# A change to a kernel

A Trainium2 kernel in Tile. Each change is traced through the code before it is run; then its result is given, and at the end why.

## The inputs

From the reference program:

~~~python
D_MODEL = 1024
BATCH = 1
SEQ = 1024
DEPTH = 2
DEC_BATCH = 1
DEC_SEQ = 64
PAST_LEN = 512
CHUNK = 64
PLE_DIM = 256
EPS = 1e-6
NEG_INF = -1e30
Q_BLOCK = 128
MLA_HEADS = 8
MLA_NOPE = 64
MLA_ROPE = 32
MLA_V = 64
MLA_Q_RANK = 256
MLA_KV_RANK = 128
MLA_WIDTH = MLA_HEADS * MLA_V
ROPE_THETA = 10000.0
POOL_WINDOWS = (2, 4, 8, 16)
POOL_GROUP_DIM = 64
POOL_WIDTH = 4 * POOL_GROUP_DIM
POOL_HIST = 15
CA_HEADS = 4
CA_HEAD_DIM = 64
CA_WIDTH = CA_HEADS * CA_HEAD_DIM
CA_LEFT_CHUNKS = 8
CA_WINDOW = CA_LEFT_CHUNKS * CHUNK
CA_MAX_REL = 128
N_BRANCH = 3
IN_SIZES = (MLA_Q_RANK, MLA_KV_RANK + MLA_ROPE, MLA_WIDTH, POOL_WIDTH, POOL_WIDTH, 3 * CA_WIDTH, CA_WIDTH, N_BRANCH * D_MODEL)
IN_TOTAL = MLA_Q_RANK + MLA_KV_RANK + MLA_ROPE + MLA_WIDTH + 2 * POOL_WIDTH + 4 * CA_WIDTH + N_BRANCH * D_MODEL
kernel_name = "hybrid_stream_mla_pool_chunkattn_step"
~~~

The reference program's inputs, by name, type and shape:

~~~text
x_prompt: float32 [1, 1024, 1024]
x_sample: float32 [1, 64, 1024]
cache_mla_ckv: float32 [2, 1, 512, 128]
cache_mla_krope: float32 [2, 1, 512, 32]
cache_ca_k: float32 [2, 1, 512, 4, 64]
cache_ca_v: float32 [2, 1, 512, 4, 64]
state_pool: float32 [2, 1, 15, 256]
p_prompt: float32 [2, 1, 1024, 256]
p_sample: float32 [2, 1, 64, 256]
norm_in: float32 [2, 1024]
w_in: float32 [2, 1024, 5536]
mla_q_norm: float32 [2, 256]
mla_w_uq: float32 [2, 256, 768]
mla_kv_norm: float32 [2, 128]
mla_w_ukv: float32 [2, 128, 1024]
mla_qn_nope: float32 [2, 64]
mla_qn_rope: float32 [2, 32]
mla_kn_nope: float32 [2, 64]
mla_kn_rope: float32 [2, 32]
w_o_mla: float32 [2, 512, 1024]
pool_w: float32 [2, 4, 64, 64]
pool_scale: float32 [2, 256]
w_o_pool: float32 [2, 256, 1024]
ca_qn: float32 [2, 64]
ca_kn: float32 [2, 64]
ca_rel_bias: float32 [2, 4, 257]
w_o_ca: float32 [2, 256, 1024]
w_out: float32 [2, 1024, 1024]
ple_norm: float32 [2, 1024]
w_ple_gate: float32 [2, 1024, 1024]
w_ple_proj: float32 [2, 256, 1024]
~~~

## The kernel

This version passes the check below. Parts that the changes do not touch are left out, as marked.

~~~python
from contextlib import ExitStack
import numpy as np
import concourse.bacc as bacc
import concourse.bass as bass
import concourse.tile as tile
from concourse import mybir
from concourse.bass_utils import run_bass_kernel_spmd
F32 = mybir.dt.float32
F32R = mybir.dt.float32r
BF16 = mybir.dt.bfloat16
AF = mybir.ActivationFunctionType
ALU = mybir.AluOpType
AX = mybir.AxisListType
PSUM = bass.MemoryType.PSUM
DRAM = bass.MemoryType.DRAM
L = 2
T = 1088
H = T // 2
C = H // 2
KT = 1600
EPS = 1e-6
NEG = -1e30
Z_HQ, Z_CKV, Z_KR, Z_QC, Z_KC, Z_VC, Z_UB = 0, 2, 3, 4, 6, 8, 10
Z_GA, Z_GB, Z_GC, Z_MIX = 12, 16, 18, 20
NZ = 44
W_ORDER = (0, 4, 1, 5, 2, 6, 3, 7, 8, 9) + tuple(range(10, 22))
# ... lines 27 to 32 stand in the diff
    def __init__(self, src, out, begin=None, mid=None):
        self.src, self.out, self.begin, self.mid = src, out, begin, mid
class K:
    def __init__(self, nc, tc, d):
        self.nc, self.tc, self.d = nc, tc, d
        self.tasks = []
    @staticmethod
    def raw(ap):
        return ap.bitcast(F32) if ap.dtype == F32R else ap
# ... lines 42 to 48 stand in the diff
                return
            try:
# ... lines 51 to 56 stand in the diff
    def hi(self, out, src, e="a"):
        nc = self.nc
        if e == "a":
            nc.scalar.copy(out, src)
        elif e == "v":
            nc.vector.tensor_copy(out, src)
        else:
            nc.gpsimd.tensor_scalar(out, src, 1.0, 1.0, op0=ALU.mult, op1=ALU.mult)
    def lo(self, out, src, hi, e="v"):
        (self.nc.vector if e == "v" else self.nc.gpsimd).tensor_sub(out, src, hi)
    def split(self, src, hi, lo, eh="a", el="v"):
        self.hi(hi, src, eh)
        self.lo(lo, src, hi, el)
    def mm3(self, ps, wh, wl, xh, xl, first=True, last=True):
        mm = self.nc.tensor.matmul
        mm(ps, lhsT=wh, rhs=xh, start=first, stop=False)
        mm(ps, lhsT=wh, rhs=xl, start=False, stop=False)
        mm(ps, lhsT=wl, rhs=xh, start=False, stop=last)
    def pool(self, name, side="left", bufs=1, **kw):
        return self.tc.tile_pool(name=name, bufs=bufs, side=side, reuse_waits="tile", **kw)
    def setup(self, es):
        tc, nc, d = self.tc, self.nc, self.d
        c = es.enter_context(tc.tile_pool(name="const", bufs=1))
        dp = es.enter_context(tc.tile_pool(name="scratch", bufs=1, space=DRAM))
        self.pg = es.enter_context(tc.tile_pool(name="pg", bufs=2, space=PSUM))
        self.pn = es.enter_context(tc.tile_pool(name="pn", bufs=2, space=PSUM))
        self.po = es.enter_context(tc.tile_pool(name="po", bufs=2, space=PSUM))
        self.sw = c.tile([128, NS], F32, name="sw")
        self.ld(self.sw, d["sw"])
        self.gn, self.gh = [], []
        for l in range(L):
            g = c.tile([128, NG], F32, name=f"gn{l}")
            self.ld(g, d["gains"][l])
            gh = c.tile([128, NG], F32, name=f"gh{l}")
            nc.vector.tensor_scalar(gh, g, -0.5, None, op0=ALU.mult)
            nc.vector.tensor_scalar(gh[:, G_CQ:G_CQ + 1], g[:, G_CQ:G_CQ + 1], -0.0625, None, op0=ALU.mult)
            self.gn.append(g)
            self.gh.append(gh)
# ... lines 95 to 98 left out
        self.cp = es.enter_context(tc.tile_pool(name="chain", bufs=3))
# ... lines 100 to 115 left out
        self.cq_d = f("cq", [2, 2, 128, T], F32R)
        self.ck_d = f("ck", [2, 128, KT], F32R)
        self.kr_d = f("kr", [2, 32, KT], F32R)
        self.q_d = f("q", [8, 2, 96, T], F32R)
        self.k_d = f("k", [4, 2, 128, KT], F32R)
        self.qc_d = f("qc", [2, 2, 128, T], F32R)
        self.kc_d = f("kc", [2, 2, 128, KT], F32R)
        self.vc_d = f("vc", [128, 13, 4, 128], F32R)
# ... lines 124 to 128 left out
    def rstd(self, sqs, col, ng, dst, w=T):
        nc = self.nc
        nb = (w + 127) // 128
        n = nb * ng
        ps = self.pn.tile([128, 512], F32, tag="n", name="ms")
        for b in range(nb):
            c0 = min(b * 128, w - 128)
            for i, sq in enumerate(sqs):
                nc.tensor.matmul(ps[:, b * ng:(b + 1) * ng], lhsT=sq[:, c0:c0 + 128], rhs=self.sw[:, col:col + ng],
                                 start=i == 0, stop=i == len(sqs) - 1)
        yield
        ch = self.cp.tile([128, 3, 32], F32, tag="chain", name="chain")
        r0, a, r = (ch[:, i, :n] for i in range(3))
        nc.scalar.activation(r0, ps[:, :n], AF.Abs_reciprocal_sqrt, bias=self.eps)
        nc.vector.tensor_mul(a, r0, r0)
        nc.vector.scalar_tensor_tensor(a, ps[:, :n], EPS, a, op0=ALU.add, op1=ALU.mult)
        nc.vector.scalar_tensor_tensor(r, a, 3.0, r0, op0=ALU.subtract, op1=ALU.mult)
        yield
        pt = self.pn.tile([128, 512], F32, tag="n", name="rT")
        nc.tensor.transpose(pt[:n, :128], r, self.ident)
        rt = self.cp.tile([32, 128], F32, tag="rt", name="rt")
        nc.vector.tensor_copy(rt[:n], pt[:n, :128])
        rd = self.dp.tile([ng, w], F32, name=f"rd{self.nr}")
        self.nr += 1
        m = nb - 1
        self.ld(rd[:, :m * 128].rearrange("g (b c) -> b g c", c=128), rt[:m * ng])
        self.ld(rd[:, m * 128:], rt[m * ng:n, m * 128 - (w - 128):])
        for g in range(ng):
            p = 128 // ng
            self.ld(dst[g * p:(g + 1) * p], rd[g:g + 1].to_broadcast([p, w]))
        yield
    def bop_tiles(self, pool):
        self.bop = {n: tuple(pool.tile([128, 4, H], F32R, name=f"{n}{s}") for s in "hl") for n in BOPS}
    def operand(self, n, f, kbs, eh, el):
        nc = self.nc
        for i, kb in enumerate(kbs):
            b11, b12, b21, b22 = f[kb]
            src = {"B11": b11, "T1": b12, "T2": b22, "B21": b21, "B22": b22, "T3": b11, "T4": b21}[n]
# ... lines 167 to 172 left out
            h, lo = self.bop[n]
            self.split(src, h[:, kb], lo[:, kb], eh[i % len(eh)], el[i % len(el)])
# ... lines 175 to 186 left out
    def quarters(a, b):
        return a[:, :H], a[:, H:], b[:, :H], b[:, H:]
    def gemm_pools(self, es):
        self.wp = es.enter_context(self.pool("wp", self.G))
    def gemm(self, pairs):
        nc, wp = self.nc, self.wp
        raw, wop, tmp = {}, {}, {}
        N = len(pairs)
        LA = 2
        def load(p, kh):
            if p < N:
                r = wp.tile([128, 4, 256], F32, tag="wraw", name="wraw", bufs=self.nraw)
                self.ld(r, pairs[p].src(kh))
                raw[p, kh] = r
        def prep(i):
# ... lines 202 to 204 left out
            a11, a21 = raw[p, 0][:, :, :128], raw[p, 0][:, :, 128:]
            a12, a22 = raw[p, 1][:, :, :128], raw[p, 1][:, :, 128:]
# ... lines 207 to 211 left out
            if n == "S2":
                t("S1", "S1", a21, a22, nc.vector.tensor_add)
                src = t("S2", "S2", tmp["S1"], a11, nc.vector.tensor_sub)
            elif n == "S3":
                src = t("S3", "S3", a11, a21, nc.vector.tensor_sub)
            elif n == "S4":
                src = t("S4", "S3", a12, tmp["S2"], nc.vector.tensor_sub)
            elif n == "S1":
                src = tmp["S1"]
            else:
                src = {"A11": a11, "A12": a12, "A22": a22}[n]
            hl = wp.tile([128, 2, 4, 128], F32R, tag="wop", name="wop", bufs=3)
            self.split(src, hl[:, 0], hl[:, 1], "a", "g" if j in (2, 4, 5) else "v")
# ... lines 225 to 233 left out
        for p, pair in enumerate(pairs):
# ... lines 235 to 238 left out
            for j in range(7):
                hl = wop.pop(p * 7 + j)
                bh, bl = self.bop[BOPS[j]]
                ps = self.pg.tile([128, 2, 512], F32, tag="g", name="g")
# ... lines 243 to 275 left out
    def half(t, ti):
        return t[:, ti * H:(ti + 1) * H].rearrange("p (a c) -> p a c", a=2)
# ... lines 278 to 325 left out
    def w_pairs(self, l, begin):
        nc, d = self.nc, self.d
        gh, zd = self.gh[l], self.z_d[l]
# ... lines 329 to 337 left out
            return S["sp"].tile([128, T], dt, tag=tag, name=name)
        def store_hl(t, dsts, rows=slice(0, 128)):
            h, lo = tmp("hi", "zh", F32R), tmp("lo", "zl", F32R)
# ... lines 341 to 344 left out
        def norm(tiles, col, ng, gcol, dst):
            sqs = []
            for i, t in enumerate(tiles):
                sq = tmp("sq" if i == 0 else "r", "sq")
# ... lines 349 to 372 left out
        ptok, stok = slice(0, 1024), slice(1024, T)
        def keydst(dt, rows=slice(0, 128)):
            return [(dt[0][rows, :1024], dt[1][rows, :1024], ptok), (dt[0][rows, 1536:], dt[1][rows, 1536:], stok)]
        def values(j, t):
            for b0, nb in ((0, 4), (4, 4), (12, 1)):
                ps = self.pn.tile([128, 4, 128], F32, tag="n", name="vt")
                for b in range(nb):
                    c0 = 960 if b0 == 12 else (b0 + b) * 128
                    nc.tensor.transpose(ps[:, b], t[:, c0:c0 + 128], self.ident)
                yield
                h = tmp("hi", "vh", F32R)[:, :1024].rearrange("p (b h c) -> p b h c", b=4, h=2)
                p0 = 64 if b0 == 12 else 0
                if p0:
                    nc.gpsimd.memset(h[:64, :nb].bitcast(F32), 0.0)
                src = ps[p0:, :nb].rearrange("p b (h c) -> p b h c", h=2)
                self.split(src, h[p0:, :nb, :, :64], h[p0:, :nb, :, 64:])
                self.st(self.vc_d[l][:, b0:b0 + nb, 2 * j:2 * j + 2], h[:, :nb])
                yield
        def caches():
            for j in range(2):
                t = tmp("sq", "kcache")
                self.ld(t[:, :512], d["cak_c"][l, j])
                yield
                h, lo = tmp("hi", "zh", F32R), tmp("lo", "zl", F32R)
                self.split(t[:, :512], h[:, :512], lo[:, :512], "a", "g")
                self.st(self.kc_d[l][j, 0][:, 1024:1536], h[:, :512])
                self.st(self.kc_d[l][j, 1][:, 1024:1536], lo[:, :512])
                yield
            t = tmp("sq", "ckvcache")
# ... lines 402 to 404 left out
            h, lo = tmp("hi", "zh", F32R), tmp("lo", "zl", F32R)
            self.split(t[:, :512], h[:, :512], lo[:, :512], "a", "g")
            self.split(t[64:96, 512:1024], h[64:96, 512:1024], lo[64:96, 512:1024], "a", "g")
            for i, x in enumerate((h, lo)):
# ... lines 409 to 411 left out
            t = tmp("sq", "vcache")[:, :1024].rearrange("p (b h c) -> p b h c", b=4, h=4)
            self.ld(t, d["cav_c"][l])
            yield
            for i in range(2):
                h = tmp("hi", "vh", F32R)[:, :1024].rearrange("p (b h c) -> p b h c", b=2, h=4)
                self.split(t[:, 2 * i:2 * i + 2], h[..., :64], h[..., 64:], "a", "g")
                self.st(self.vc_d[l][:, 8 + 2 * i:10 + 2 * i], h)
                yield
        def done(k):
            a, b = z.pop(k), z.pop(k + 1)
            if k == Z_HQ:
                def dst(i, t):
                    store_hl(t, [(self.cq_d[l][0, i], self.cq_d[l][1, i], slice(0, T))])
                self.tasks.append(norm([a, b], S_256, 1, G_Q, dst))
            elif k == Z_CKV:
# ... lines 427 to 429 left out
                def dst2(i, t):
                    self.st(d["krope"][l], t[64:96])
                    store_hl(t, keydst(self.kr_d[l], slice(0, 32)), slice(64, 96))
                self.tasks.append(norm([a], S_128, 1, G_KV, dst1))
                self.tasks.append(norm([b], S_QH, 2, G_KR, dst2))
            elif k in (Z_QC, Z_KC):
                for j, t in enumerate((a, b)):
                    def dst(_, t, j=j):
# ... lines 438 to 440 left out
                        else:
                            store_hl(t, [(self.qc_d[l][j, 0], self.qc_d[l][j, 1], slice(0, T))])
                    self.tasks.append(norm([t], S_64, 2, G_CQ if k == Z_QC else G_CK, dst))
            else:
                for j, t in enumerate((a, b)):
                    if k == Z_VC:
                        self.st(d["cav"][l][j], t)
                        self.tasks.append(values(j, t))
                    else:
                        self.st(zd[k + j], t)
        def out(k, mi, ti, op, ps, sb):
            m = k + mi
            if m not in z:
                z[m] = S["sp"].tile([128, T], F32, tag="z", name="z", bufs=4)
            o = self.half(z[m], ti)
            nc.vector.tensor_tensor(o, sb, ps, op=op)
            nc.gpsimd.tensor_mul(o, o, self.half(self.r, ti))
# ... lines 458 to 463 left out
            if (mi, ti) == (0, 1):
                done(k)
        def pair(i, p):
            return Pair(lambda kh: d["win"][l, p, kh], lambda *a: out(2 * p, *a), start if i == 0 else None,
                        lambda j: self.fill(2))
        return [pair(i, p) for i, p in enumerate(W_ORDER)], lambda: S["es"].close()
    def finish(self, xo, x, m, ti, l, gcol):
        c = slice(ti * H, ti * H + H)
        self.st(xo[m][:, c], x[m][:, c])
        self.sumsq(x[m], (m, ti) in ((0, 0), (4, 1)), ti)
        self.late.append(lambda e="g": self.gain(x[m][:, c], l, gcol, m, e))
    def gains(self, j):
        while len(self.late) > (2 if j < 6 else 3):
# ... lines 477 to 480 left out
    def out_pairs(self, l):
# ... lines 482 to 489 left out
        def out(p, mi, ti, op, ps, sb):
            o = self.half(x[p + 4 * mi], ti)
# ... lines 492 to 494 left out
            self.finish(self.xa_d[l], x, p + 4 * mi, ti, l, G_PLE)
# ... lines 496 to 501 left out
    def ple_pairs(self, l):
# ... lines 503 to 506 left out
        def new(src):
            t = self.xp.tile([128, T], F32, tag="x", name="x", bufs=8)
            self.ld(t, src)
# ... lines 510 to 516 left out
        def out(p, mi, ti, op, ps, sb):
# ... lines 518 to 520 left out
            nc.vector.tensor_mul(t, t, self.half(self.r, ti))
            nc.scalar.activation(t, t, AF.Sigmoid)
            g, o = self.half(pp[m], ti), self.half(x[m], ti)
            nc.vector.tensor_mul(g, g, t)
            nc.gpsimd.tensor_add(o, o, g)
            if last:
                self.st(xo[m][:, ti * H:(ti + 1) * H], x[m][:, ti * H:(ti + 1) * H])
            else:
                self.finish(xo, x, m, ti, l + 1, G_IN)
# ... lines 530 to 549 left out
        return [Pair(lambda kh, p=p: d["wpg"][l, p, kh], lambda *a, p=p: out(p, *a), lambda p=p: begin(p),
                     mid if p == 3 else None) for p in range(4)], next_begin
    def attention(self, units, look=2):
        pv = []
        n = len(units)
        for i in range(n + look + 1):
            t = units[i - look] if look <= i < n + look else None
# ... lines 557 to 563 stand in the diff
                t.transposes(0)
            if i < n:
                units[i].exp()
            if t:
                t.transposes(4)
# ... lines 569 to 597 stand in the diff
        def norm():
            nc.vector.reciprocal(st[:, 3:4], st[:, 2:3])
            nc.gpsimd.tensor_scalar(u.p[:, :n], u.p[:, :n], st[:, 3:4], 1.0, op0=ALU.mult, op1=ALU.mult)
        u.norm = norm
    def unit(self, u, blocks, n, grp, qb, v, o, r0):
# ... lines 603 to 608 stand in the diff
            if samp:
                u.end()
        u.weigh = weigh
    def transp(self, p, bb, cols, grp, samp, half):
        if not bb:
            return
        nc = self.nc
        w = 64 if samp else 128
        o = 0 if samp else 128 * half
        ps = self.pn.tile([128, 4, 128], F32, tag="n", name="pT")
        for j, c0 in enumerate(cols):
            nc.tensor.transpose(ps[:, j], p[:, c0:c0 + 128], self.ident)
        for b in bb:
            if b // 4 not in grp:
                grp[b // 4] = self.sp.tile([128, 4, 2, 256], F32R, tag="PT", name="PT", bufs=4)
            grp.setdefault("have", {}).setdefault(b, set()).add(half)
        j = 0
        while j < len(bb):
            m = min(len(bb) - j, 4 - bb[j] % 4)
            t = grp[bb[j] // 4][:, bb[j] % 4:bb[j] % 4 + m]
            self.split(ps[:, j:j + m, 128 - w:], t[:, :, 0, o:o + w], t[:, :, 1, o:o + w], "a", "v")
            j += m
    def weigh(self, grp, v, o, r0, c0, w):
        nc = self.nc
        have = grp["have"]
        if w == 256:
            for b, hs in have.items():
                if len(hs) == 1:
                    z = 128 * (1 - next(iter(hs)))
                    nc.gpsimd.memset(grp[b // 4][:, b % 4, :, z:z + 128].bitcast(F32), 0.0)
        ps = self.po.tile([128, 512], F32, tag="o", name="pv")
        bl = sorted(have)
        for i, b in enumerate(bl):
            t = grp[b // 4]
# ... lines 643 to 647 left out
        nc.vector.tensor_add(o[r0:r0 + 64, c0:c0 + w], ps[:64, :w], t[:64, :w])
    def gated(self, l, o, gate, i):
        g = self.sp.tile([128, T], F32, tag="gate", name="gate", bufs=1)
# ... lines 651 to 654 left out
    def ca_units(self, l):
        nc, d, sp = self.nc, self.d, self.sp
        hd, ot, vt = {}, {}, {}
        def load(h):
            if h > 3:
                return self.mla_load(0)
            r, j = slice(64 * (h % 2), 64 * (h % 2) + 64), h // 2
# ... lines 662 to 678 stand in the diff
        def unit(h, qb, grp):
            u = Unit()
            samp = qb == 8
            blocks = list(range(8, 13)) if samp else list(range(max(0, qb - 4), qb + 1))
            n = 576 if samp else 128 * len(blocks)
            nb = 2 if n > 512 else 1
            w = n // nb
            k0 = 1024 if samp else 128 * blocks[0]
            q0 = 960 if samp else 128 * qb
            def o():
                if h // 2 not in ot:
                    ot[h // 2] = sp.tile([128, T], F32, tag="o", name="o", bufs=2)
                return ot[h // 2]
            def end():
                if h % 2:
# ... lines 694 to 700 stand in the diff
                        load(0)
                    load(h + 1)
                q, k1, k2, bp, bs = hd[h]
                ps = self.pg.tile([128, 2, 512], F32, tag="g", name="S")
                for kk in (k1, k2):
# ... lines 706 to 712 stand in the diff
                                               op0=ALU.add, scale=1.0, scalar=-3e38, op1=ALU.max, accum_out=st[:, 0:1])
                self.softmax(u, s[:, :n], n, 0, st, 1.0)
            u.scores = scores
            return u
        units = []
        for h in range(4):
            grp = None
            for qb in range(9):
                if qb % 2 == 0:
                    grp = {}
                units.append(unit(h, qb, grp))
        return units
    def mla_load(self, h):
        if h > 7:
            return
        l, sp = self.l, self.sp
        while self.ready["k"] <= h // 2 or self.ready["q"] <= h:
            self.fill()
        j, i = h // 2, h % 2
        t = []
        for n, (a, tag) in enumerate(((T, "Q0"), (T, "Q1"), (KT, "K0"), (KT, "K1"))):
            x = sp.tile([128, a], F32R, tag=tag, name=tag)
            if n < 2:
                self.ld(x[0:96], self.q_d[l][h, n])
            else:
# ... lines 738 to 767 stand in the diff
        scale = float(np.float32(96.0) ** np.float32(-0.5))
        self.l = l
        ot = {}
        class Unit:
            pass
        def unit(h, qb, grp):
            u = Unit()
            samp = qb == 8
            blocks = list(range(8, 13)) if samp else list(range(qb + 1))
            n = 576 if samp else 128 * len(blocks)
            nb = 2 if n > 512 else 1
            w = n // nb
            k0 = 1024 if samp else 0
            q0 = 960 if samp else 128 * qb
            def o():
                if h // 2 not in ot:
                    ot[h // 2] = sp.tile([128, T], F32, tag="o", name="o", bufs=2)
                return ot[h // 2]
            def end():
                if h % 2:
                    j = h // 2
# ... lines 789 to 798 stand in the diff
                ps = self.pg.tile([128, 2, 512], F32, tag="g", name="S")
                ww = max(w, 256)
                for i, (q, k) in enumerate(((qh, kh), (qh, kl), (ql, kh))):
                    for c in range(nb):
                        nc.tensor.matmul(ps[:, c, :ww], lhsT=q[0:96, q0:q0 + 128], rhs=k[0:96, k0 + c * w:k0 + c * w + ww],
                                         start=i == 0, stop=i == 2 and (samp or c < nb - 1))
                if not samp:
                    nc.tensor.matmul(ps[:, nb - 1, w - 64:w], lhsT=self.mq, rhs=self.mk, start=False, stop=True)
                st = sp.tile([128, 4], F32, tag="st", name="st", bufs=4)
                pv = ps[:, :nb, :w]
                nc.vector.tensor_reduce(st[:, 0:1], pv, axis=AX.XY, op=ALU.max)
                self.softmax(u, pv, n, nb, st, scale)
            u.scores = scores
            return u
        units = []
        for h in range(8):
            grp = None
            for qb in range(9):
                if qb % 2 == 0:
                    grp = {}
                units.append(unit(h, qb, grp))
# ... lines 820 to 825 stand in the diff
            s2 = es.enter_context(self.pool("s2e", self.B, 2))
            yield from self.ple_proj(l, s2)
        while self.ready["o"] < 2:
            yield
        with ExitStack() as es:
            s2 = es.enter_context(self.pool("s2b", self.B, 2))
            yield from self.merge_bc(l, s2)
    def keys(self, l, sp):
# ... lines 834 to 840 stand in the diff
            self.ld(ck[i], self.ck_d[l][i])
        yield
        pend = []
        def apply(j, t, r):
            nc.vector.tensor_mul(t, t, r)
            for c in (slice(0, 800), slice(800, KT)):
                h = sp.tile([128, 800], F32R, tag="h", name="kh", bufs=2)
                lo = sp.tile([128, 800], F32R, tag="h", name="kl", bufs=2)
                self.split(t[:, c], h, lo, "a", "g")
                self.ld(self.k_d[l][j, 0][:, c], h)
                self.ld(self.k_d[l][j, 1][:, c], lo)
                yield
# ... lines 853 to 869 stand in the diff
            yield from self.rstd([sq], S_64, 2, r, KT)
            pend = [apply(j, t, r)]
        for f in pend:
            yield from f
    def queries(self, l, sp):
        nc, d = self.nc, self.d
        cq = [sp.tile([128, 2, T], F32R, tag=f"cq{i}", name="cq", bufs=1) for i in range(2)]
        for i in range(2):
            for j in range(2):
                self.ld(cq[i][:, j], self.cq_d[l][i, j])
        gcs = sp.tile([128, T], F32, tag="gcs", name="gcs", bufs=1)
        self.ld(gcs, d["cs"])
        nc.vector.tensor_scalar(gcs, gcs, self.gh[l][:, G_QH:G_QH + 1], None, op0=ALU.mult)
        yield
        pend = []
        def apply(h, t, r):
            nc.gpsimd.tensor_mul(t, t, r)
            rot = sp.tile([128, T], F32, tag="sq", name="rot", bufs=2)
# ... lines 888 to 898 stand in the diff
            yield
        for h in range(8):
            wr = sp.tile([128, 2, 128], F32, tag="wr", name="wr")
# ... lines 902 to 919 stand in the diff
            pend = [apply(h, t, r)]
        for f in pend:
            yield from f
    def pool_branch(self, l, sp):
        nc, d = self.nc, self.d
        zd = self.z_d[l]
        W = 1120
        for j in range(2):
            u = sp.tile([128, W], F32, tag="pu", name="pu")
# ... lines 929 to 935 left out
            g = sp.tile([128, T], F32, tag="pg", name="pgate")
# ... lines 937 to 940 left out
            def dbl(dst, src, s, p0=0):
                nc.gpsimd.tensor_add(dst[p0:, s:], src[p0:, s:], src[p0:, :W - s])
                nc.scalar.copy(dst[p0:, :s], src[p0:, :s])
# ... lines 944 to 958 left out
            nc.vector.scalar_tensor_tensor(pl[:, :1024], b[:, 16:1040], sc, u[:, 16:1040], op0=ALU.mult, op1=ALU.subtract)
            nc.vector.scalar_tensor_tensor(pl[:, 1024:], b[:, 1056:], sc, u[:, 1056:], op0=ALU.mult, op1=ALU.subtract)
# ... lines 961 to 963 left out
            hi = sp.tile([128, T], F32R, tag="ph", name="ph")
            lo = sp.tile([128, T], F32R, tag="plo", name="plo")
            self.split(pl, hi, lo, "a", "g")
            wr = sp.tile([128, 128], F32, tag="pw", name="pw")
            self.ld(wr, d["poolw"][l, j])
            wh = sp.tile([128, 2, 128], F32R, tag="pwh", name="pwh")
            self.split(wr, wh[:, 0], wh[:, 1])
            yield
            yield
            o = sp.tile([128, T], F32, tag="po", name="po")
            for c0, c1 in CH3:
                ps = self.po.tile([128, 512], F32, tag="o", name="pbm")
                self.mm3(ps[:, :c1 - c0], wh[:, 0], wh[:, 1], hi[:, c0:c1], lo[:, c0:c1])
                nc.vector.scalar_tensor_tensor(o[:, c0:c1], ps[:, :c1 - c0], self.gn[l][:, G_PS + j:G_PS + j + 1],
                                               g[:, c0:c1], op0=ALU.mult, op1=ALU.mult)
                yield
            self.ld(self.mbo_d[l][j], o)
    def merge_bc(self, l, sp):
        nc, d = self.nc, self.d
        zd = self.z_d[l]
        for ti in range(2):
            tc_ = slice(ti * H, ti * H + H)
            hl = []
            for j in range(4):
                t = sp.tile([128, H], F32, tag="of", name="of")
                self.ld(t, (self.mbo_d[l][j] if j < 2 else self.o_d[l][j - 2])[:, tc_])
                h = sp.tile([128, H], F32R, tag=f"oh{j}", name="oh", bufs=1)
                lo = sp.tile([128, H], F32R, tag=f"ol{j}", name="ol", bufs=1)
                self.split(t, h, lo, "a", "g")
                hl.append((h, lo))
                yield
            for m in range(8):
                wr = sp.tile([128, 4, 128], F32, tag="wr", name="wr")
                self.ld(wr, d["wbc"][l, m])
                g1 = sp.tile([128, H], F32, tag="g1", name="g1")
                self.ld(g1, zd[Z_MIX + 8 + m][:, tc_])
                g2 = sp.tile([128, H], F32, tag="g2", name="g2")
                self.ld(g2, zd[Z_MIX + 16 + m][:, tc_])
                w = sp.tile([128, 2, 4, 128], F32R, tag="w", name="w")
                self.split(wr, w[:, 0], w[:, 1])
                yield
                for g, b in ((g1, 0), (g2, 2)):
                    for c in range(2):
                        cc = slice(c * C, c * C + C)
                        ps = self.po.tile([128, 512], F32, tag="o", name="mps")
                        for k in (b, b + 1):
                            self.mm3(ps[:, :C], w[:, 0, k], w[:, 1, k], hl[k][0][:, cc], hl[k][1][:, cc], k == b, k == b + 1)
                        nc.vector.tensor_mul(g[:, cc], g[:, cc], ps[:, :C])
# ... lines 1012 to 1014 left out
    def ple_proj(self, l, sp):
        nc, d = self.nc, self.d
        for ti in range(2):
            tc_ = slice(ti * H, ti * H + H)
            hl = []
            for j in range(2):
                t = sp.tile([128, H], F32, tag="of", name="pf")
                self.ld(t, d["p"][l, j][:, tc_])
                h = sp.tile([128, H], F32R, tag=f"oh{j}", name="ph", bufs=1)
                lo = sp.tile([128, H], F32R, tag=f"ol{j}", name="pl", bufs=1)
                self.split(t, h, lo, "a", "g")
                hl.append((h, lo))
                yield
            for m in range(8):
                wr = sp.tile([128, 2, 128], F32, tag="wr", name="wr")
                self.ld(wr, d["wpp"][l, m])
                w = sp.tile([128, 2, 2, 128], F32R, tag="w", name="w")
                self.split(wr, w[:, 0], w[:, 1])
                o = sp.tile([128, H], F32, tag="g1", name="o")
                yield
                for c in range(2):
                    cc = slice(c * C, c * C + C)
                    ps = self.po.tile([128, 512], F32, tag="o", name="pps")
                    for k in range(2):
                        self.mm3(ps[:, :C], w[:, 0, k], w[:, 1, k], hl[k][0][:, cc], hl[k][1][:, cc], k == 0, k == 1)
                    nc.scalar.copy(o[:, cc], ps[:, :C])
                yield
                self.ld(self.pp_d[l][m][:, tc_], o)
    def last_pair(self, l):
        self.mg = ExitStack()
        self.mg.enter_context(self.pool("pad", self.B)).tile([128, 1024], F32, name="pad")
        op = self.mg.enter_context(self.pool("ohl", self.B))
        hl = []
        for j in range(4):
            h = op.tile([128, T], F32R, name=f"oh{j}")
            lo = op.tile([128, T], F32R, name=f"ol{j}")
            if j < 3:
                t = self.sp.tile([128, T], F32, tag="of", name="of", bufs=1)
# ... lines 1053 to 1055 left out
            self.split(t, h, lo, "a", "v")
            hl.append((h, lo))
        return hl
    def merge(self, l, hl):
        nc, d = self.nc, self.d
        zd = self.z_d[l]
        sp = self.mg.enter_context(self.pool("mg", self.B, 2))
        f = {}
        tl = {}
        def load(m):
            wr = sp.tile([128, 4, 128], F32, tag="wr", name="wr")
            self.ld(wr, d["woa"][l, m])
# ... lines 1068 to 1072 left out
            self.split(wr, w[:, 0], w[:, 1])
# ... lines 1074 to 1076 left out
        for i, m in enumerate(order):
# ... lines 1078 to 1080 left out
            for ti in range(2):
                ps = self.pg.tile([128, 2, 512], F32, tag="g", name="mps")
                for k in range(4):
                    for c in range(2):
                        cc = slice(ti * H + c * C, ti * H + (c + 1) * C)
                        self.mm3(ps[:, c, :C], w[:, 0, k], w[:, 1, k], hl[k][0][:, cc], hl[k][1][:, cc], k == 0, k == 3)
                nc.vector.tensor_tensor(self.half(g, ti), self.half(g, ti), ps[:, :, :C], op=ALU.mult)
                nc.gpsimd.tensor_add(self.half(mb, ti), self.half(mb, ti), self.half(g, ti))
# ... lines 1089 to 1092 left out
def program(nc, tc, d):
    with ExitStack() as es:
        k = K(nc, tc, d)
        k.setup(es)
        k.late = []
        k.nraw = 2
        bes, ges = ExitStack(), ExitStack()
        def pools():
            k.gemm_pools(ges)
            k.xes = ExitStack()
            k.xp = k.xes.enter_context(k.pool("x", k.G))
        k.B, k.O, k.G = "left", "right", "right"
        k.bop_tiles(bes.enter_context(k.pool("bop", k.B)))
        pools()
        pairs, close = k.w_pairs(0, k.start)
        k.gemm(pairs)
        k.drain()
        for l in range(L):
# ... lines 1111 to 1117 stand in the diff
            k.G = k.B
            k.B, k.O = k.O, k.B
            pools()
            pairs = k.out_pairs(l)
            ple, nb = k.ple_pairs(l)
            pairs += ple
            if l < L - 1:
                w, close = k.w_pairs(l + 1, nb)
# ... lines 1126 to 1133 left out
def pack(i):
# ... lines 1135 to 1151 left out
    qr = f["mla_qn_rope"]
    g[:, :, G_QH] = np.concatenate([f["mla_qn_nope"], qr, rot32(qr)], 1)
    g[:, :, G_KN] = np.concatenate([f["mla_kn_nope"]] * 2, 1)
# ... lines 1155 to 1163 left out
    sw[:64, S_64] = sw[64:, S_64 + 1] = sw[:64, S_QH] = 1.0 / 64
    sw[64:96, S_QH + 1] = 1.0 / 32
# ... lines 1166 to 1208 left out
    bs = np.zeros((L, 4, 128, 576), np.float32)
    bs[:, :, 64:] = rb[:, :, np.clip(kk - qq, -128, 128) + 128]
    o["bias_s"] = bs
# ... lines 1212 to 1214 left out
def unpack(r):
# ... lines 1216 to 1219 left out
    ckv, kr, ck, cv = tok(r["ckv"]), tok(r["krope"]), tok(r["cak"]), tok(r["cav"])
    pool = lambda a: ca(a.reshape(L, 256, 15).transpose(0, 2, 1)[:, None])
    return (ca(y[None, :1024]), ca(y[None, 1024:]),
            ca(ckv[:, :, :1024]), ca(kr[:, :, :1024]), ca(hd(ck[:, :, 512:1024])), ca(hd(cv[:, :, 512:1024])), pool(r["poolp"]),
            ca(ckv[:, :, 1024:]), ca(kr[:, :, 1024:]), ca(hd(ck[:, :, 1024:])), ca(hd(cv[:, :, 1024:])), pool(r["pools"]))
# ... lines 1225 to 1234 left out
~~~

## The check

Each version is built for the chip and then run in the instruction-level simulator with its race detector on. The run must end, and the outputs must be finite and agree with the reference within bounds. A version can fail by a data race, a semaphore race, a deadlock, NaN or inf, wrong values, a read of memory that it has not written, or a refusal by the build. The simulator fills memory that was never written with NaN and refuses most reads of bytes that still belong to an earlier tile. Tile gives a tile its slot at its first write; tiles of one tag take their slots in the order in which the code first writes them, while other ready work may be reordered; a deadlock over slots is found when the kernel is built. The race detector takes semaphore waits and drains, with what follows from them, as order. Queue order serves between TensorE's matmuls and transposes, except in the row-tile case below; on another engine it does not order a compute instruction's write after an earlier compute instruction's read, whatever the distance. It also counts as data races, when nothing orders them, two engines on one PSUM bank and 32-partition quadrant, reads included; two matmuls from different row tiles of one tiling mode into one bank and quadrant; and two Pool instructions in which different Q7 cores both read or both write the same 16 partitions, the cores being counted from each operand's start partition. A wait on an engine's compute instruction covers its earlier compute instructions. Most reads of SBUF or PSUM bytes last written under another tensor's name are refused, padding included.

## Change 1, to the kernel above

~~~diff
--- before.py
+++ after.py
@@ -27,6 +27,7 @@
 G_IN, G_PLE, G_Q, G_KV, G_KR, G_QH, G_KN, G_CQ, G_CK, G_PS, NG = 0, 8, 16, 18, 19, 20, 21, 22, 23, 24, 26
 S_1024, S_256, S_128, S_64, S_QH, NS = 0, 1, 2, 3, 5, 7
 CH3 = ((0, 364), (364, 728), (728, T))
+RATE_CA, RATE_MLA = 0.3, 0.17
 PROD = ("A11", "S2", "A12", "S3", "S1", "A22", "S4")
 BOPS = ("B11", "T2", "B21", "T3", "T1", "T4", "B22")
 class Pair:
@@ -42,7 +43,7 @@
     def ld(self, out, in_):
         self.nc.sync.dma_start(out=self.raw(out), in_=self.raw(in_))
     def st(self, out, in_):
-        self.nc.gpsimd.dma_start(out=self.raw(out), in_=self.raw(in_))
+        self.nc.sync.dma_start(out=self.raw(out), in_=self.raw(in_))
     def fill(self, n=1):
         for _ in range(n):
             if not self.tasks:
@@ -51,6 +52,11 @@
                 next(self.tasks[0])
             except StopIteration:
                 self.tasks.pop(0)
+    def pace(self, x):
+        self.due += x * self.rate
+        n = int(self.due)
+        self.due -= n
+        self.fill(n)
     def drain(self):
         while self.tasks:
             self.fill()
@@ -557,7 +563,7 @@
             todo, pv = pv, []
             if i < n:
                 units[i].scores()
-                self.fill(self.nfill)
+                self.pace(units[i].work)
             for f in todo:
                 f()
             if t:
@@ -569,29 +575,23 @@
             if i < n:
                 units[i].norm()
             if t:
-                self.fill(self.nfill)
+                self.pace(t.work)
             if t and t.last:
                 pv.append(t.weigh)
     def attn_phase(self, l):
         with ExitStack() as es:
             self.heads = {}
             self.ready = {"k": 0, "q": 0, "o": 0}
-            with self.pool("s2k", self.B, 2) as sk, self.pool("s2q", self.B, 2) as sq:
-                a = [self.keys(l, sk), self.queries(l, sq)]
-                while a:
-                    for g in list(a):
-                        try:
-                            next(g)
-                        except StopIteration:
-                            a.remove(g)
             self.sp = es.enter_context(self.pool("at", self.O, 2))
             self.tasks.append(self.stream2(l))
+            self.due, self.rate = 0, RATE_CA
             self.attention(self.ca_units(l) + self.mla_units(l))
             self.drain()
             return self.last_pair(l)
     def softmax(self, u, s, n, nb, st, scale):
         nc = self.nc
-        u.p = self.sp.tile([128, 1024], F32, tag="P", name="P", bufs=3)
+        if not hasattr(u, "p"):
+            u.p = self.sp.tile([128, 1024], F32, tag="P", name="P", bufs=3)
         v = u.p[:, :n].rearrange("p (a c) -> p a c", a=nb) if nb else u.p[:, :n]
         nc.vector.tensor_scalar(st[:, 1:2], st[:, 0:1], -scale, None, op0=ALU.mult)
         u.exp = lambda: nc.scalar.activation(v, s, AF.Exp, bias=st[:, 1:2], scale=scale, accum_out=st[:, 2:3])
@@ -603,6 +603,7 @@
         samp = qb == 8
         cols = [min(128 * i, n - 128) for i in range(len(blocks))]
         u.last = samp or qb % 2 == 1
+        u.work = len(blocks)
         u.transposes = lambda i: self.transp(u.p, blocks[i:i + 4], cols[i:i + 4], grp, samp, qb % 2)
         def weigh():
             self.weigh(grp, v, o(), r0, 1024 if samp else 256 * (qb // 2), 64 if samp else 256)
@@ -662,17 +663,16 @@
             q = sp.tile([128, T], F32R, tag="Q0", name="Q")
             k1 = sp.tile([128, KT], F32R, tag="K0", name="K1")
             k2 = sp.tile([128, KT], F32R, tag="K1", name="K2")
-            bp = sp.tile([128, 640], F32, tag="bp", name="bp", bufs=1)
-            bs = sp.tile([128, 576], F32, tag="bs", name="bs", bufs=1)
+            bp = sp.tile([128, 640], F32, tag="bp", name="bp")
+            bs = sp.tile([128, 576], F32, tag="bs", name="bs")
             for i, (qr, kk) in enumerate(((slice(0, 64), k1), (slice(64, 128), k2))):
                 self.ld(q[qr], self.qc_d[l][j, i][r])
                 self.ld(kk[0:64], self.kc_d[l][j, i][r])
                 self.ld(kk[64:128], self.kc_d[l][j, i][r])
             self.ld(bp, d["bias_p"][l, h])
             self.ld(bs, d["bias_s"][l, h])
-            if h % 2 == 0:
-                vt[j] = sp.tile([128, 13, 2, 128], F32R, tag="V", name="V", bufs=2)
-                self.ld(vt[j], self.vc_d[l][:, :, h:h + 2])
+            vt[h] = sp.tile([128, 13, 128], F32R, tag="V", name="V")
+            self.ld(vt[h], self.vc_d[l][:, :, h])
             hd[h] = (q, k1, k2, bp, bs)
         class Unit:
             pass
@@ -694,7 +694,7 @@
                     self.gated(l, ot[h // 2], self.z_d[l][Z_GC + h // 2], h // 2)
                     self.ready["o"] += 1
             u.end = end
-            self.unit(u, blocks, n, grp, qb, lambda b: vt[h // 2][:, b, h % 2], o, 64 * (h % 2))
+            self.unit(u, blocks, n, grp, qb, lambda b: vt[h][:, b], o, 64 * (h % 2))
             def scores():
                 if qb == 0:
                     if h == 0:
@@ -706,7 +706,7 @@
                     for c in range(nb):
                         nc.tensor.matmul(ps[:, c, :w], lhsT=q[:, q0:q0 + 128], rhs=kk[:, k0 + c * w:k0 + (c + 1) * w],
                                          start=kk is k1, stop=kk is k2)
-                s = sp.tile([128, 640], F32, tag="s", name="s")
+                s = u.p = sp.tile([128, 1024], F32, tag="P", name="P", bufs=3)
                 st = sp.tile([128, 4], F32, tag="st", name="st", bufs=4)
                 v3 = lambda t: t.rearrange("p (a c) -> p a c", a=nb)
                 nc.vector.tensor_tensor_reduce(out=v3(s[:, :n]), in0=ps[:, :nb, :w], in1=v3(bs if samp else bp[:, 640 - n:]),
@@ -738,30 +738,30 @@
                 self.ld(x[0:64], self.k_d[l][j, n - 2][64 * i:64 * i + 64])
                 self.ld(x[64:96], self.kr_d[l][n - 2])
             t.append(x)
-        if i == 0:
-            self.vt = getattr(self, "vt", {})
-            self.vt[j] = self.values(l, j)
+        v = self.values(l, h)
+        self.vt[h] = v
         self.heads[h] = t
-    def values(self, l, j):
+    def values(self, l, h):
         nc, sp = self.nc, self.sp
-        if j == 0:
+        if h == 0:
+            self.vt = {}
             self.ckf = sp.tile([128, KT], F32, tag="ckf", name="ckf", bufs=1)
             self.ld(self.ckf[:, :1024], self.d["ckv"][l][:, :1024])
             self.ld(self.ckf[:, 1024:1536], self.d["ckv_c"][l])
             self.ld(self.ckf[:, 1536:], self.d["ckv"][l][:, 1024:])
             self.wv = sp.tile([128, 512], F32, tag="wv", name="wv", bufs=1)
             self.ld(self.wv, self.d["wukv"][l][:, 512:])
-        v = sp.tile([128, 13, 2, 128], F32R, tag="V", name="V", bufs=2)
+        v = sp.tile([128, 13, 128], F32R, tag="V", name="V")
         nc.gpsimd.memset(v[0:64, 12].bitcast(F32), 0.0)
-        for b0, nb in ((0, 4), (4, 4), (8, 4), (12, 1)):
-            ps = self.po.tile([128, 4, 128], F32, tag="o", name="vps")
+        for b0, nb in ((0, 8), (8, 5)):
+            ps = self.po.tile([128, 8, 64], F32, tag="o", name="vps")
             for b in range(nb):
                 c0 = min((b0 + b) * 128, KT - 128)
-                nc.tensor.matmul(ps[:, b], lhsT=self.ckf[:, c0:c0 + 128], rhs=self.wv[:, j * 128:(j + 1) * 128],
+                nc.tensor.matmul(ps[:, b], lhsT=self.ckf[:, c0:c0 + 128], rhs=self.wv[:, h * 64:(h + 1) * 64],
                                  start=True, stop=True)
-            p0 = 64 if b0 == 12 else 0
-            src = ps[p0:, :nb].rearrange("p b (h c) -> p b h c", h=2)
-            self.split(src, v[p0:, b0:b0 + nb, :, :64], v[p0:, b0:b0 + nb, :, 64:])
+            for b1, b2, p0 in ((b0, min(b0 + nb, 12), 0), (12, b0 + nb, 64)):
+                if b1 < b2:
+                    self.split(ps[p0:, b1 - b0:b2 - b0], v[p0:, b1:b2, :64], v[p0:, b1:b2, 64:])
         return v
     def mla_units(self, l):
         nc, d, sp = self.nc, self.d, self.sp
@@ -789,10 +789,10 @@
                     self.gated(l, ot[j], self.z_d[l][Z_GA + j], 2 + j if j < 3 else None)
                     self.oa3 = ot[j]
             u.end = end
-            self.unit(u, blocks, n, grp, qb, lambda b: self.vt[h // 2][:, b, h % 2], o, 64 * (h % 2))
+            self.unit(u, blocks, n, grp, qb, lambda b: self.vt[h][:, b], o, 64 * (h % 2))
             def scores():
-                if qb == 0:
-                    self.nfill = 1
+                if h == 0 and qb == 0:
+                    self.rate = RATE_MLA
                 if qb == 1:
                     self.mla_load(h + 1)
                 qh, ql, kh, kl = self.heads[h]
@@ -820,6 +820,10 @@
         return units
     def stream2(self, l):
         with ExitStack() as es:
+            yield from self.keys(l, es.enter_context(self.pool("s2k", self.B, 2)))
+        with ExitStack() as es:
+            yield from self.queries(l, es.enter_context(self.pool("s2q", self.B, 2)))
+        with ExitStack() as es:
             s2 = es.enter_context(self.pool("s2p", self.B, 1))
             yield from self.pool_branch(l, s2)
         with ExitStack() as es:
@@ -834,7 +838,7 @@
         nc, d = self.nc, self.d
         ck = [sp.tile([128, KT], F32R, tag=f"ck{i}", name="ck", bufs=1) for i in range(2)]
         w = sp.tile([128, 2, 512], F32R, tag="w", name="w", bufs=1)
-        wr = sp.tile([128, 512], F32, tag="wr", name="wr", bufs=1)
+        wr = sp.tile([128, 800], F32, tag="h", name="wr", bufs=2)[:, :512]
         self.ld(wr, d["wukv"][l][:, :512])
         self.split(wr, w[:, 0], w[:, 1], "a", "g")
         for i in range(2):
@@ -853,17 +857,16 @@
             self.ready["k"] += 1
         for j in range(4):
             t = sp.tile([128, KT], F32, tag="t", name="kt", bufs=2)
-            sq = sp.tile([128, KT], F32, tag="sq", name="ksq", bufs=2)
+            sq = sp.tile([128, KT], F32, tag="sq", name="ksq", bufs=1)
             m = slice(j * 128, j * 128 + 128)
-            for c0 in (0, 800):
-                ps = self.pg.tile([128, 2, 512], F32, tag="g", name="kps")
-                for c in range(2):
-                    cc = slice(c0 + 400 * c, c0 + 400 * c + 400)
-                    self.mm3(ps[:, c, :400], w[:, 0, m], w[:, 1, m], ck[0][:, cc], ck[1][:, cc])
-                v2 = lambda x: x[:, c0:c0 + 800].rearrange("p (a c) -> p a c", a=2)
-                nc.scalar.activation(v2(sq), ps[:, :, :400], AF.Square)
-                nc.vector.tensor_scalar(v2(t), ps[:, :, :400], self.gh[l][:, G_KN:G_KN + 1], None, op0=ALU.mult)
-                yield
+            for c0 in range(0, KT, 400):
+                ps = self.po.tile([128, 512], F32, tag="o", name="kps")
+                cc = slice(c0, c0 + 400)
+                self.mm3(ps[:, :400], w[:, 0, m], w[:, 1, m], ck[0][:, cc], ck[1][:, cc])
+                nc.scalar.activation(sq[:, cc], ps[:, :400], AF.Square)
+                nc.vector.tensor_scalar(t[:, cc], ps[:, :400], self.gh[l][:, G_KN:G_KN + 1], None, op0=ALU.mult)
+                if c0 == 400 or c0 == 1200:
+                    yield
             for f in pend:
                 yield from f
             r = sp.tile([128, KT], F32, tag="r", name="kr", bufs=2)
@@ -888,11 +891,11 @@
             nc.scalar.copy(rot[64:96], t[96:128])
             yield
             nc.vector.tensor_add(t[64:96], t[64:96], rot[64:96])
-            hi = sp.tile([128, T], F32R, tag="h", name="qh", bufs=3)
+            hi = sp.tile([128, T], F32R, tag="h", name="qh", bufs=2)
             self.hi(hi[:96], t[:96], "a")
             self.ld(self.q_d[l][h, 0], hi[:96])
             yield
-            lo = sp.tile([128, T], F32R, tag="h", name="ql", bufs=3)
+            lo = sp.tile([128, T], F32R, tag="h", name="ql", bufs=2)
             nc.vector.tensor_sub(lo[:96], t[:96], hi[:96])
             self.ld(self.q_d[l][h, 1], lo[:96])
             self.ready["q"] += 1
@@ -902,18 +905,17 @@
             self.ld(wr, d["wuq"][l, h])
             w = sp.tile([128, 2, 2, 128], F32R, tag="w", name="w")
             self.split(wr, w[:, 0], w[:, 1])
-            t = sp.tile([128, T], F32, tag="t", name="qt", bufs=3)
+            t = sp.tile([128, T], F32, tag="t", name="qt", bufs=2)
             sq = sp.tile([128, T], F32, tag="sq", name="qsq", bufs=2)
-            for ti in range(2):
-                ps = self.pg.tile([128, 2, 512], F32, tag="g", name="qps")
-                for c in range(2):
-                    cc = slice(ti * H + c * C, ti * H + c * C + C)
-                    for k in range(2):
-                        self.mm3(ps[:, c, :C], w[:, 0, k], w[:, 1, k], cq[0][:, k, cc], cq[1][:, k, cc], k == 0, k == 1)
-                nc.scalar.activation(self.half(sq, ti), ps[:, :, :C], AF.Square)
-                nc.vector.tensor_mul(self.half(t, ti), ps[:, :, :C], self.half(gcs, ti))
-                yield
-            r = sp.tile([128, T], F32, tag="r", name="qr", bufs=2)
+            for c0, c1 in CH3:
+                ps = self.po.tile([128, 512], F32, tag="o", name="qps")
+                cc, n = slice(c0, c1), c1 - c0
+                for k in range(2):
+                    self.mm3(ps[:, :n], w[:, 0, k], w[:, 1, k], cq[0][:, k, cc], cq[1][:, k, cc], k == 0, k == 1)
+                nc.scalar.activation(sq[:, cc], ps[:, :n], AF.Square)
+                nc.vector.tensor_mul(t[:, cc], ps[:, :n], gcs[:, cc])
+                yield
+            r = sp.tile([128, T], F32, tag="r", name="qr", bufs=1)
             yield from self.rstd([sq], S_QH, 2, r)
             for f in pend:
                 yield from f
@@ -1111,7 +1113,6 @@
             close()
             ges.close()
             bes.close()
-            k.nfill = 2
             hl = k.attn_phase(l)
             k.bop_tiles(bes.enter_context(k.pool("bop", k.O)))
             k.merge(l, hl)
~~~

### Trace

**Step 1. The diff in order.**
- `RATE_CA, RATE_MLA`, `pace`: a fractional count of `fill` calls replaces `nfill`.
- `st`: moves from the Pool DMA queue to the SP queue.
- `attention`: two `fill` calls become `pace(units[i].work)` and `pace(t.work)`.
- `attn_phase`: keys and queries no longer run before the "at" pool opens; they move into `stream2`.
- `softmax`: makes `u.p` only if absent; CA scores now write into a "P" tile, and tag "s" goes.
- `unit`: sets `u.work`.
- CA `load`: `bp` and `bs` get 2 buffers; `vt[h]` is one head, [128,13,128], tag "V", 2 slots.
- `mla_load`, `values`: V per head; two "o" PSUM tiles [128,8,64] per call instead of four per pair.
- MLA `scores`: sets the rate once.
- `keys`, `queries`: PSUM moves from "g" (2 banks) to "o" (1 bank); wr, sq, h, t and r lose buffers or share tags.
- `k.nfill = 2` goes.

**Step 2. `pace` and the tasks.** Does any caller still read `nfill`? Both printed uses are replaced. `self.due, self.rate = 0, RATE_CA` runs before `attention`, in each layer. A CA unit with 5 blocks adds 1.5 per call, so 1 fill and 0.5 carried. Could the loop `while self.ready["k"] <= h // 2 or self.ready["q"] <= h: self.fill()` never end? For h=0 it needs all of `keys` (k reaches 4), then `queries` until q is 1. `stream2` waits on `ready["o"] < 2` only after both. It ends.

**Step 3. `st` on SP.** The SP queue may carry a plain copy. The Trainium skill says casts and accumulation need the GpSimd queue; the printed stores go from F32 or F32R, both seen as F32 through `raw`, so nothing casts. Semaphores are Tile's.

**Step 4. Tag "P".** `s = u.p = sp.tile([128, 1024], F32, tag="P", name="P", bufs=3)` is first written in `scores` of unit i; the last printed reader is `transposes(4)` at step i+2. At step i the live tiles are i, i-1 and i-2: three slots, three tiles. `exp` then reads and writes the same `[:, :n]` range elementwise on ScalarE, and n is at most 640. This holds.

**Step 5. `keys` and `queries`.** In `keys`, c0 takes 0, 400, 800, 1200; each 400 columns fit one bank and are read by `activation` and `tensor_scalar` before any yield. `wr` has 512 of 800 columns written by the DMA and only those read. In `queries`, CH3 gives 364, 364, 360 columns. The "r" tag has one slot: r_1 is written in `rstd` before `apply(0)` reads r_0 in the code. Is that a cycle? `nc.gpsimd.tensor_mul(t, t, r)` of head 0 needs only t_0 and r_0, so it can be scheduled ahead of the DMA into r_1. No cycle there. Tag "h", two slots: hi_0, lo_0, hi_1; hi_0 is freed by its store and by the subtraction for lo_0. Fine.

**Step 6. Values and indices.** For (0,8) only blocks 0 to 7 pass `b1 < b2`; for (8,5) the pairs are (8,12,0) and (12,13,64), reading `ps[64:, 4:5]`. Block 12 starts at column 1472, so partitions 64 to 127 are columns 1536 to 1599. The memset fills `v[0:64, 12]`. Columns `h * 64` agree with the old `j * 128` with h-in-pair times 64. 8 × 64 fp32 is exactly one bank. Each matmul is its own group on its own columns, so `start=True` clearing the bank's bits harms nothing. Numbers are right.

**Step 7. Slots of "V".** Tags "V" of CA and MLA share one pool with two slots. Old tiles held two heads each; now each head takes one. When is a third tile first written, and who still reads the first?

CA `scores` runs `load(h + 1)` at qb 0. `attention` does `todo, pv = pv, []`, then `scores()`, then the todo weighs; with look=2, t is unit i-2, and its weigh runs one step after. At step i = (3,0): unit i-1 is (2,8), unit i-2 is (2,7). The weigh of (2,7) runs at step i+1 and that of (2,8) at i+2, both reading `vt[2]`. So when `load(4)`, that is `mla_load(0)`, runs, V of CA heads 2 and 3 hold both slots, and head 2 still has readers later in the code.

For a DMA into V (CA heads 2 and 3) that only delays the DMA, as the weighs do not need it. Does the same hold for `values`?

**Step 8. `values` against tag "o".** The calls in code order at `mla_load(0)`:
1. `nc.gpsimd.memset(v[0:64, 12]...)` is the first write of the new V: it waits until V of CA head 2 is released.
2. vps A, from `self.po.tile([128, 8, 64], F32, tag="o", name="vps")`: eight matmuls, then `split` into `v[..., :64]` and `v[..., 64:]`.
3. vps B: five matmuls, then its splits.
4. Later: weigh of (2,7) with `ps = self.po.tile([128, 512], F32, tag="o", name="pv")`, then that of (2,8).

`po` has bufs=2. The splits write into V, so they cannot run before V has its slot; vps A and B are read only by those splits, so neither is released before. The pv tiles are of the same tag and later in the code, so they are first written after A and B, which occupy both slots.

The chain: pv of (2,7) needs a slot from A or B; A and B need the split; the split needs the new V's slot; that needs head 2's V released; that needs the matmuls of weigh (2,7) and (2,8), which need pv. It closes on itself. Could reordering open it? Moving the weigh's matmul ahead would need pv to precede A within one tag, which the order of first writes forbids. Could the other V slot serve? Head 3's V is read later still.

**Step 9. The same place later.** In MLA, `mla_load(h + 1)` runs at qb 1. At that step t is (h-1,8); the weigh of (h-1,7) stands in todo after `scores()`, and (h-1,8) one step later. V of h-1 and h hold both slots again, so the same cycle recurs at each head. In the earlier code a pair's V replaced one whose last weigh lay a whole head back, so the splits never waited on a later pv.

Lines 643 to 647 in `weigh` are left out, but `v` is passed there and the weigh is its only use.

**Step 10. Space.** "at" loses 13312 (V) and 5120 (s) and gains 4864 bytes, while s2q (58368 bytes) now stands beside it. The constants and some tiles are not printed, so no total can be formed.

**Step 11. Weighing.** The cycle between tag "V" (2 slots) and tag "o" (2 slots) does not depend on a schedule and is first met in layer 0 at CA head 3, qb 0, when the build allots slots. Nothing else found comes before it; space remains unsummed. The forecast is a deadlock found at the build.

Verdict before the run: it deadlocks (chance of passing: 6 in 100).

### Result

The version deadlocked.

~~~text
DeadlockException: Deadlock detected!
Tile V_7124 (needed by I-7125, InstMemset from kernel.py::755) is waiting for a slot of tag 'V' (without tag= or offset=, a tile's tag is its name) of pool 'at' (bufs=2); all of that tag's slots are held by V_6196, V_6675.
Tile gate_8526 (needed by I-8527, InstDMACopy from kernel.py::44) is waiting for a slot of tag 'gate' (without tag= or offset=, a tile's tag is its name) of pool 'at' (bufs=1); all of that tag's slots are held by gate_7707.
Tile K0_7603 (needed by I-7604, InstDMACopy from kernel.py::44) is waiting for a slot of tag 'K0' (without tag= or offset=, a tile's tag is its name) of pool 'at' (bufs=2); all of that tag's slots are held by K0_7112, K1_6663.
Tile K1_7606 (needed by I-7607, InstDMACopy from kernel.py::44) is waiting for a slot of tag 'K1' (without tag= or offset=, a tile's tag is its name) of pool 'at' (bufs=2); all of that tag's slots are held by K1_7115, K2_6664.
Tile w_7585 (needed by I-7586, InstTensorCopy from kernel.py::66) is waiting for a slot of tag 'w' (without tag= or offset=, a tile's tag is its name) of pool 's2q' (bufs=2); all of that tag's slots are held by w_7230, w_7392.
Tile Q0_7599 (needed by I-7600, InstDMACopy from kernel.py::44) is waiting for a slot of tag 'Q0' (without tag= or offset=, a tile's tag is its name) of pool 'at' (bufs=2); all of that tag's slots are held by Q0_7108, Q_6662.
Tile pv_7186 (needed by I-7187, InstMatmult from kernel.py::645) is waiting for a slot of tag 'o' of pool 'po' (bufs=2); all of that tag's slots are held by vps_7126, vps_7137.
Tile Q1_8026 (needed by I-8027, InstDMACopy from kernel.py::44) is waiting for a slot of tag 'Q1' (without tag= or offset=, a tile's tag is its name) of pool 'at' (bufs=2); all of that tag's slots are held by Q1_7110, Q1_7601.
[cut]
~~~

## Trying a fix

Steps 7 to 9 found it: V_7124 is the new V, V_6196 and V_6675 those of CA heads 2 and 3, vps_7126 and vps_7137 vps A and B, pv_7186 the waiting pv. Loading at qb 3 follows the last old weigh and costs no space.

~~~diff
--- before.py
+++ after.py
@@ -697,7 +697,7 @@
             self.unit(u, blocks, n, grp, qb, lambda b: vt[h][:, b], o, 64 * (h % 2))
             def scores():
-                if qb == 0:
-                    if h == 0:
-                        load(0)
+                if h == 0 and qb == 0:
+                    load(0)
+                if qb == 3:
                     load(h + 1)
                 q, k1, k2, bp, bs = hd[h]
@@ -794,5 +794,5 @@
                 if h == 0 and qb == 0:
                     self.rate = RATE_MLA
-                if qb == 1:
+                if qb == 3:
                     self.mla_load(h + 1)
                 qh, ql, kh, kl = self.heads[h]
~~~

The weigh of (h-1,8) stands after `scores()` of (h,2), so at (h,3) every reader of the replaced V precedes `values` in code, and its splits no longer wait on a later pv. Each head is still loaded before its first unit. No bytes are added. The unsummed space of "at" beside s2q, the one-slot "r" of `queries`, or a race hidden so far could still fail; a pass is likelier. Chance of passing: 77 in 100.

The patched version passed the check.

The run confirms the cure: "V" and "o" keep two slots each, and no wait is added by hand. It was not run on a chip. The two hunks ran together, so neither is proven alone. Given up is lead time for all of a head's loads, Q, K and biases included: six units, not nine in CA or eight in MLA. Moving only `values`, or a third "V" slot (6656 bytes) if it fits, should open the ring by the same argument. That the weighs read V rests on lines 643 to 647, which are left out, and on `v` being passed nowhere else.

## Why change 1 failed

The deciding rule comes from the check's text: tiles of one tag are first written in code order, so a later pv tile cannot pass the vps tiles, whose splits wait for V. Before the change `values` also took "o" slots ahead of later pv tiles, but a V tile held two heads. The one replaced at CA step (3,0) served heads 0 and 1, last weighed at (2,2).

On a chip. The build stops while the instructions are being ordered, so no program exists and nothing reaches a chip.

The trace in hindsight. Step 8 decided it, with step 7's weigh times. One overstatement, step 9: "the same cycle recurs at each head". `mla_load` returns for h above 7, so MLA heads 0 to 6 call `values` for a next head and head 7 does not; the build stopped before those later rings. Step 10's space doubt is settled by the patched version, which keeps these tiles and passes. So is step 5's answer of no cycle over the single "r" slot: the patched version leaves that slot and the order of `rstd` and `apply` as they were.

To carry over. When a change makes a tag's slots come up for reuse sooner, check whether the producer fills every slot of a second tag while waiting for the first, and whether the old tile's last reader needs that second tag later in code order.
